# A change to a kernel

A Trainium2 kernel in raw Bass. Each change is traced through the code before it is run; then its result is given, and at the end why.

## The inputs

From the reference program:

~~~python
D_MODEL = 1024
BATCH = 1
SEQ = 512
DEPTH = 2
DEC_BATCH = 8
DEC_SEQ = 4
PAST_LEN = 4096
PAGE_SIZE = 128
POOL_WIDTH = 256
POOL_WINDOWS = (2, 4, 8, 16)
POOL_GROUPS = 4
POOL_GROUP_DIM = POOL_WIDTH // POOL_GROUPS
POOL_HIST = max(POOL_WINDOWS) - 1
CONV_WIDTH = 256
CONV_K = 31
CONV_HIST = CONV_K - 1
N_HEADS = 8
QK_NOPE = 64
QK_ROPE = 32
V_HEAD = 64
Q_LORA = 192
KV_LORA = 128
ROPE_BASE = 10000.0
Q_BLOCK = 128
SCONV_WIDTH = 256
SCONV_K = 3
SCONV_HIST = SCONV_K - 1
N_BRANCH = 4
IN_COLS = POOL_WIDTH + 2 * CONV_WIDTH + Q_LORA + KV_LORA + QK_ROPE + 3 * SCONV_WIDTH + N_BRANCH * D_MODEL
N_GROUPS = 4
EXPERTS_PER_GROUP = 4
N_EXPERTS = N_GROUPS * EXPERTS_PER_GROUP
TOP_K = 2
D_FF_EXPERT = 256
ALPHA = (2 * DEPTH) ** 0.25
BETA = (8 * DEPTH) ** -0.25
LN_EPS = 1e-5
RMS_EPS = 1e-6
kernel_name = 'hybrid_pool_conv_mla_shortconv_hmoe_step'
~~~

The reference program's inputs, by name, type and shape:

~~~text
x_prompt: float32 [1, 512, 1024]
x_sample: float32 [8, 4, 1024]
cache_ckv: float32 [2, 320, 128, 128]
cache_krope: float32 [2, 320, 128, 32]
state_pool: float32 [2, 8, 15, 256]
state_conv: float32 [2, 8, 30, 256]
state_sconv: float32 [2, 8, 2, 256]
page_table: int32 [8, 32]
ln1_g: float32 [2, 1024]
ln1_b: float32 [2, 1024]
ln2_g: float32 [2, 1024]
ln2_b: float32 [2, 1024]
w_in: float32 [2, 1024, 5984]
pool_w: float32 [2, 4, 64, 64]
pool_scale: float32 [2, 256]
conv_w: float32 [2, 31, 256]
conv_b: float32 [2, 256]
conv_ln_g: float32 [2, 256]
conv_ln_b: float32 [2, 256]
q_norm_g: float32 [2, 192]
kv_norm_g: float32 [2, 128]
w_uq: float32 [2, 192, 768]
w_uk: float32 [2, 128, 8, 64]
w_uv: float32 [2, 128, 8, 64]
sconv_w: float32 [2, 3, 256]
p_pool: float32 [2, 256, 1024]
p_conv: float32 [2, 256, 1024]
p_attn: float32 [2, 512, 1024]
p_sconv: float32 [2, 256, 1024]
w_o: float32 [2, 1024, 1024]
router_g: float32 [2, 1024, 4]
router_g_b: float32 [2, 4]
router_e: float32 [2, 1024, 16]
router_e_b: float32 [2, 16]
exp_w_gate: float32 [2, 16, 1024, 256]
exp_w_up: float32 [2, 16, 1024, 256]
exp_w_down: float32 [2, 16, 256, 1024]
~~~

## The kernel

This version passes the check below. Parts that the changes do not touch are left out, as marked.

~~~python
from contextlib import ExitStack
import concourse.bass as bass
from concourse import mybir
ALU = mybir.AluOpType
ACT = mybir.ActivationFunctionType
AX = mybir.AxisListType
F32 = mybir.dt.float32
I32 = mybir.dt.int32
P = 128
D = 1024
KD = D // P
SEQ = 512
# ... lines 13 to 23 left out
NH, NOPE, ROPE, VH = 8, 64, 32, 64
# ... lines 25 to 49 left out
def due(k, sem, n):
    return sem, k.base.get(sem.num, 0) + n
# ... lines 52 to 54 left out
    def step(self, ins):
        ins.then_inc(self.sem, 1)
        self.n += 1
# ... lines 58 to 63 left out
def slot(k, pos, tiles, width):
    return k.ring[:, pos % SLOTS, 0:tiles * width].rearrange("p (k n) -> p k n", k=tiles)
def fill(k, sp, pos, tiles, width, src):
    before = [p for p in range(pos) if p not in POS_SKIP]
# ... lines 68 to 70 left out
    sp.dma_start(slot(k, pos, tiles, width), src).then_inc(k.w_in[pos % SLOTS], 16)
# ... lines 72 to 93 left out
def load_start(k):
    nc = k.nc
    @nc_block(nc)
    def _(block):
# ... lines 98 to 106 left out
        def _(act):
            act.dma_start(k.ident[:], k.d["c_ident"]).then_inc(k.z_out, 16)
# ... lines 109 to 114 left out
            act.dma_start(k.pages[:], pt.broadcast_to([P, DB * NPAGE])).then_inc(k.s_const, 16)
# ... lines 116 to 144 left out
        def _(pe):
            pe.wait_ge(*due(k, k.z_out, 16))
            for u in range(8):
                pe.wait_ge(*due(k, k.s_x[u // 2], 16))
                for j in range(4):
                    f = 4 * (u % 2) + j
                    t = nc.tensor.transpose(k.ps[:, u, j * P:(j + 1) * P], k.xin[:, u // 2, f * P:(f + 1) * P], k.ident[:])
                t.then_inc(k.s_xt, 1)
            pe.wait_ge(*due(k, k.s_x[4], 32))
            for h in range(2):
                pe.wait_ge(*due(k, k.s_xc, h + 1))
                for f in range(KD):
                    t = nc.tensor.transpose(k.ps[:, h, f * HS:(f + 1) * HS], k.xins[0:HS, h, f * P:(f + 1) * P],
                                            k.ident[0:HS, 0:HS])
# ... lines 159 to 181 left out
def first_index(k, dve):
    nc = k.nc
    dve.wait_ge(*due(k, k.s_const, 16 * 10))
    for q in range(8):
        pages = k.pages[:].rearrange("p (n q) -> p n q", q=8)[:, :, q]
        mine = k.pick[:, q:q + 1].broadcast_to([P, DB * LOADS])
# ... lines 188 to 210 left out
    for name, at, n in ROWS:
        queue.dma_start(k.prow[at:at + n, :], d[name][one].rearrange("a (c p) -> (a c) p", p=P)).then_inc(k.s_prm, 16)
    for at, lo, n, out in ((40, 0, P, 0), (41, P, QL - P, 0), (41, 0, 2 * P - QL, QL - P)):
# ... lines 214 to 225 left out
def project(k, l, n2):
    nc, d, ps = k.nc, k.d, k.ps
    @nc_block(nc)
    def _(block):
        @block.sync
        def _(sp):
# ... lines 232 to 237 left out
            for t, r in ((0, P), (1, QL - P)):
                src = d["w_uq"][one, t * P:t * P + r, :].rearrange("a p (h n) -> p (a h) n", h=NH)
                sp.dma_start(k.wuqn[0:r, t].rearrange("p (h n) -> p h n", h=NH), src[:, :, 0:NOPE]).then_inc(k.s_prm2, 16)
                sp.dma_start(k.wuqr[0:r, t].rearrange("p (h n) -> p h n", h=NH), src[:, :, NOPE:NOPE + ROPE]).then_inc(k.s_prm2, 16)
# ... lines 242 to 248 left out
            sp.dma_start(k.rbias[:, 0:NG], d["router_g_b"][one].broadcast_to([P, NG])).then_inc(k.s_prm2, 16)
            sp.dma_start(k.rbias[:, NG:NG + NE], d["router_e_b"][one].broadcast_to([P, NE])).then_inc(k.s_prm2, 16)
# ... lines 251 to 320 left out
        def _(pe):
            pe.wait_ge(*due(k, k.s_prm, 16 * 14))
            nc.tensor.transpose(ps[:, 0, 272:315], k.prow[0:43, :], k.ident[0:43, 0:43])
            for c in range(2):
                nc.tensor.transpose(ps[:, 0, 315 + c * TAPS:315 + (c + 1) * TAPS], k.crow[0:TAPS, c * P:(c + 1) * P], k.ident[0:TAPS, 0:TAPS])
            pe.wait_ge(*due(k, k.s_hist, 64))
            for c in range(2):
                nc.tensor.transpose(ps[:, 0, c * 120:(c + 1) * 120], k.hpool[0:120, c * P:(c + 1) * P], k.ident[0:120, 0:120])
                nc.tensor.transpose(ps[:, 0, 240 + c * 16:256 + c * 16], k.hsc[0:16, c * P:(c + 1) * P], k.ident[0:16, 0:16])
                for g in range(2):
                    t = nc.tensor.transpose(ps[:, 1, c * 240 + g * 120:c * 240 + (g + 1) * 120],
                                            k.hconv[0:120, g, c * P:(c + 1) * P], k.ident[0:120, 0:120])
# ... lines 333 to 352 left out
            for c in range(2):
                for s, (src, hist) in enumerate(((k.up_p, POOLH), (k.glu_p, CONVH))):
                    t = nc.tensor.transpose(ps[0:hist, 2, s * 256 + c * P:s * 256 + (c + 1) * P], src[:, c, SEQ:SEQ + hist], k.ident[:])
# ... lines 356 to 358 left out
                t = nc.tensor.transpose(ps[0:SCH, 3, c * P:(c + 1) * P], k.v_p[:, c, SEQ:SEQ + SCH], k.ident[:])
            t.then_inc(k.a_mm, 1)
            pe.wait_ge(*due(k, k.a_evac, 15))
            for s in range(2):
                for h in range(2):
                    for c in range(2):
                        t = nc.tensor.transpose(ps[0:HS, 4 + s, h * 256 + c * P:h * 256 + (c + 1) * P], k.kcat[:, s, c, h, :], k.ident[:])
            t.then_inc(k.a_mm, 1)
            pe.wait_ge(*due(k, k.a_evac, 16))
            for h in range(2):
                for c in range(2):
                    t = nc.tensor.transpose(ps[0:HS, 6, h * 256 + c * P:h * 256 + (c + 1) * P], k.kcat[:, 2, c, h, :], k.ident[:])
# ... lines 371 to 443 left out
def load_cache(k, pool, s, which=range(4)):
# ... lines 445 to 447 left out
        at = bass.IndirectOffsetOnAxis(ap=k.idx[:, row:row + 1], axis=0)
# ... lines 449 to 457 left out
def attend(k, l):
    nc, d, ps = k.nc, k.d, k.ps
    TURNS = 4 * 4
    S, T, O = 0, 4, 6
# ... lines 462 to 465 left out
    def width(i):
        return (i // 4 + 1) * P
    @nc_block(nc)
    def _(block):
# ... lines 470 to 489 left out
        def _(pool):
# ... lines 491 to 499 left out
            for g in range(2):
                keys = prompt(k.krp[NOPE:HEADK])[:, None].broadcast_to([ROPE, 4, 2, HP])
                nc.gpsimd.tensor_copy(k.k96[NOPE:HEADK, 4 * g:4 * g + 4].rearrange("p n (h t) -> p n h t", h=2), keys).then_inc(k.b_kk, 1)
            pool.wait_ge(*due(k, k.b_kk, 2))
# ... lines 504 to 508 left out
        def _(act):
            s = nc.scalar
            def take(name):
                act.wait_ge(*due(k, k.b_mm, B_AT[name] + 1))
# ... lines 513 to 549 left out
            taken(s.copy(k.vh[:, 2:4], bank("vv1")))
# ... lines 551 to 553 left out
            for i in range(TURNS + 2):
                if i < TURNS:
# ... lines 556 to 558 left out
                    for e in range(2):
                        s.activation(k.prob[:, i % 3, e, 0:width(i)], ps[:, S + 2 * (i % 2) + e, 0:width(i)], ACT.Exp, bias=k.nm[:, i, e:e + 1],
                                     scale=k.rqp[:, i // 4:i // 4 + 1], accum_out=k.sm[:, i, e:e + 1]).then_inc(k.c_exp, 1)
                j = i - 2
                if j >= 0:
                    if j >= 1:
                        act.wait_ge(*due(k, k.c_v, j))
                    for e in range(2):
                        act.wait_ge(*due(k, k.c_t, 2 * j + e + 1))
                        s.copy(k.probT[:, e, 0:width(j)], ps[:, T + e, 0:width(j)]).then_inc(k.c_pt, 1)
        @block.vector
        def _(dve):
            ch = Chain(k, dve, k.b_chD)
            v = nc.vector
            def take(name):
                dve.wait_ge(*due(k, k.b_mm, B_AT[name] + 1))
# ... lines 575 to 593 left out
            ch.step(v.reciprocal(k.rq[:], k.rq[:]))
# ... lines 595 to 598 left out
            ch.step(v.reciprocal(k.rk[:], k.rk[:]))
# ... lines 600 to 602 left out
            ch.step(v.reciprocal(k.rc[:], k.rc[:]))
            ch.settle()
            for c in range(2):
                ch.step(v.tensor_tensor(k.yc[:, c], k.yc[:, c], k.rc[:], ALU.mult))
            ch.settle()
            v.tensor_copy(k.stat[:, 1:2], k.eps[:, 0:1]).then_inc(k.b_z, 1)
            for t in range(2):
                take(f"qr{t}")
                taken(v.tensor_copy(k.qr[:, t], both(f"qr{t}")))
            for t in range(2):
                take(f"rot{t}")
                taken(v.tensor_tensor((k.t1, k.t2)[t][:], both(f"rot{t}"), flat(k.sin), ALU.mult))
                dve.wait_ge(*due(k, k.b_D, b_taken("D", B_AT[f"qr{t}"] + 1)))
                ch.step(v.tensor_tensor(k.qr[:, t], k.qr[:, t], flat(k.cos), ALU.mult))
            take("ql")
            taken(v.tensor_tensor(k.qs.rearrange("p b (n t) -> p b n t", t=DS), bank("ql")[:, 0, 0:NH * 32].rearrange("p (n b t) -> p b n t", n=NH, t=DS),
                                  k.rq[:, 4:36].rearrange("p (b t) -> p b t", t=DS)[:, :, None, :].broadcast_to([P, DB, NH, DS]), ALU.mult))
            ch.settle()
            dve.wait_ge(*due(k, k.b_D, b_taken("D", B_AT["rot1"] + 1)))
            for t in range(2):
                turned = (k.t1, k.t2)[t]
                ch.step(v.tensor_tensor(k.qrs[:, t], k.qr[:, t, :, HP:HN], turned[:, :, HP:HN], ALU.add))
                for j in range(4):
                    r = slice(32 * j, 32 * j + 32)
                    i = v.tensor_tensor(prompt(k.q96[NOPE:HEADK, 4 * t + j]), prompt(k.qr[r, t]), prompt(turned[r]), ALU.add)
                    if j < 3:
                        ch.step(i)
                    else:
                        i.then_inc(k.b_qr, 1)
            ch.settle()
            take("vv0")
            taken(v.tensor_copy(k.vh[:, 0:2], bank("vv0")))
            take("krn")
            v.tensor_copy(k.krn[:], bank("krn")[:, 0, 0:128].rearrange("p (i n) -> p i n", i=4)).then_inc(k.b_kr, 1)
            taken(v.tensor_copy(k.krs[0:HS], bank("krn")[0:HS, 1, 0:64].rearrange("p (i n) -> p i n", i=2)))
            take("qdr")
            dve.wait_ge(*due(k, k.b_zero, 1))
            for j in range(4):
                r = slice(32 * j, 32 * j + 32)
                src = bank("qdr")[r, 0, 0:256].rearrange("p (n h b t) -> p h b n t", n=NH, h=2, b=4)[:, :, j]
# ... lines 643 to 660 stand in the diff
                dve.wait_ge(*due(k, k.c_s, i + 1))
                s = ps[:, S + 2 * (i % 2):S + 2 * (i % 2) + 2, :]
                ch.step(v.tensor_tensor(s[:, :, w - P:w], s[:, :, w - P:w], k.cmask[:, None, :].broadcast_to([P, 2, P]), ALU.add))
                ch.settle()
# ... lines 665 to 676 stand in the diff
            m = nc.tensor
            def buffer(name):
                u = B_AT[name]
                if u >= 4:
                    engine = B_UNITS[u - 4][-1]
                    pe.wait_ge(*due(k, k.b_A if engine == "A" else k.b_D, b_taken(engine, u - 3)))
            def made(ins):
                ins.then_inc(k.b_mm, 1)
            def halves(name, terms):
                buffer(name)
                for h in range(2):
                    for n, (w, x) in enumerate(terms):
                        i = m.matmul(bank(name)[:, h, 0:HN], w, x[:, h], start=(n == 0), stop=(n == len(terms) - 1))
                made(i)
            def queries(i):
                halves(f"qn{i}", [(k.wuqn[:, t, i * P:(i + 1) * P], k.qa[:, t]) for t in range(2)])
            pe.wait_ge(*due(k, k.s_prm2, 16 * 14))
            halves("krr", [(k.sel[:, 2 * P:3 * P], k.qa[:, 1])])
            halves("kro", [(k.rotrep[:], k.qa[:, 1])])
            buffer("qss")
            for i in range(4):
                for t in range(2):
                    m.matmul(bank("qss")[:, 0, i:i + 1], columns(k.sqq[:, t], i // 2, i % 2), k.ones[:, 0:1], start=(t == 0), stop=(t == 1))
            for t in range(2):
                i = m.matmul(bank("qss")[:, 1, 0:32], k.ones[:], k.sqq[:, t, :, HP:HN], start=(t == 0), stop=(t == 1))
            made(i)
            halves("kss", [(k.ones[:], k.sqk[:])])
            halves("cmean", [(k.ones[:], k.y[:, c]) for c in range(2)])
            buffer("wuk")
            for i in range(4):
                t = m.transpose(bank("wuk")[:, 0, i * P:(i + 1) * P], k.wuk[:, i * P:(i + 1) * P], k.ident[:])
            made(t)
            queries(0)
            queries(1)
            pe.wait_ge(*due(k, k.b_sq, 1))
            halves("cvar", [(k.ones[:], k.sqc[:, c]) for c in range(2)])
            queries(2)
# ... lines 714 to 721 left out
            for h in range(NH):
# ... lines 723 to 730 left out
                    t = m.matmul(bank(f"kn{i}")[:, h, 0:HP], k.wuk[:, i * P:(i + 1) * P], k.ckvT[:, h, 0:HP], start=True, stop=True)
                made(t)
            for i in range(2):
                buffer(f"vv{i}")
                for h in range(2):
                    t = m.matmul(bank(f"vv{i}")[:, h, :], columns(k.ckvT, i, h), k.wuv[:], start=True, stop=True)
                made(t)
            buffer("ckvn")
            for i in range(4):
                m.transpose(bank("ckvn")[:, 0, i * P:(i + 1) * P], columns(k.ckvT, i // 2, i % 2), k.ident[:])
            for h in range(2):
                t = m.transpose(bank("ckvn")[0:HS, 1, h * P:(h + 1) * P], k.ckvT[:, h, HP:HN], k.ident[:])
            made(t)
            buffer("krn")
            pe.wait_ge(*due(k, k.b_kr, 1))
            for i in range(4):
                m.transpose(bank("krn")[:, 0, i * 32:(i + 1) * 32], columns(k.krp[0:32], i // 2, i % 2), k.ident[0:32, 0:32])
            for h in range(2):
                t = m.transpose(bank("krn")[0:HS, 1, h * 32:(h + 1) * 32], k.krp[0:32, h, HP:HN], k.ident[0:32, 0:32])
            made(t)
            buffer("qdr")
            pe.wait_ge(*due(k, k.b_qr, 2))
            for h in range(NH):
                t = m.matmul(bank("qdr")[:, 0, h * 32:(h + 1) * 32], k.sel[:, (h % 4) * P:(h % 4 + 1) * P], k.qrs[:, h // 4], start=True, stop=True)
            made(t)
            pe.wait_ge(*due(k, k.b_A, b_taken("A", len(B_UNITS))))
            pe.wait_ge(*due(k, k.b_D, b_taken("D", len(B_UNITS))))
            pe.wait_ge(*due(k, k.b_kk, 2))
            def scores(i):
                qb, pair = i // 4, i % 4
                if i >= 2:
                    pe.wait_ge(*due(k, k.c_exp, 2 * (i - 1)))
                for e in range(2):
                    t = m.matmul(ps[:, S + 2 * (i % 2) + e, 0:width(i)], columns(k.q96[0:HEADK, 2 * pair + e], qb // 2, qb % 2),
                                 k.k96[0:HEADK, 2 * pair + e, 0:width(i)], start=True, stop=True)
                t.then_inc(k.c_s, 1)
            def values(j):
                qb, pair = j // 4, j % 4
# ... lines 769 to 793 stand in the diff
                if 0 <= i - 3:
# ... lines 795 to 803 stand in the diff
    def quadrant(b):
        return slice(32 * b, 32 * b + 32)
    @nc_block(nc)
    def _(block):
        @block.sync
        def _(sp):
            for x in k.prompt_sems:
                sp.sem_clear(x)
            sp.wait_ge(*due(k, k.d_pv, 2 * (STEPS - BUFS) + 2))
            fill_branch(k, l, sp, 0, 0)
        @block.gpsimd
        def _(pool):
            def line_up(u):
                s, g = u // 2, u % 2
                if g == 0:
                    for b in range(4):
                        pool.wait_ge(*due(k, k.c_inr[(s % BUFS) * 4 + b], 16 * (s // BUFS + 1)))
                if u >= 2:
                    pool.wait_ge(*due(k, k.d_krt, u - 1))
                nc.gpsimd.tensor_copy(k.krl[:, g].rearrange("p j (b c) -> p b j c", b=4),
                                      k.ckr[:, s % BUFS, :, g * P:(g + 1) * P].rearrange("p b (j c) -> p b j c", c=ROPE)).then_inc(k.d_krl, 1)
            for u in range(4):
                line_up(u)
            for s in range(BUFS, STEPS):
                line_up(2 * s - 2)
                pool.wait_ge(*due(k, k.d_pv, 2 * (s - BUFS) + 2))
                load_cache(k, pool, s, range(0, 2))
                line_up(2 * s - 1)
                pool.wait_ge(*due(k, k.d_pv, 2 * (s - BUFS) + 3))
                load_cache(k, pool, s, range(2, 4))
            line_up(UNITS - 2)
            line_up(UNITS - 1)
        @block.tensor
        def _(pe):
            m = nc.tensor
            def turn(u):
                s, g = u // 2, u % 2
                if u >= 1:
                    pe.wait_ge(*due(k, k.d_krc, u))
                pe.wait_ge(*due(k, k.d_krl, u + 1))
                for j in range(4):
                    t = m.transpose(ps[:, KR, j * P:(j + 1) * P], k.krl[:, g, j, :], k.ident[:])
                t.then_inc(k.d_krt, 1)
                for b in range(4):
# ... lines 848 to 851 left out
                    for j in range(4):
                        t = m.transpose(ps[:, b % 2, j * P:(j + 1) * P], k.ckv[:, s % BUFS, b, (4 * g + j) * P:(4 * g + j + 1) * P], k.ident[:])
                    t.then_inc(k.d_kt, 1)
            def scores(u):
# ... lines 856 to 859 left out
                m.matmul(ps[:, S + u % 2, :], k.qbd[:, half, :], k.krT[:, u % 2, :], start=True, stop=False, skip_group_check=True)
                pe.wait_ge(*due(k, k.d_kcA, 2 * u + 2))
                pe.wait_ge(*due(k, k.d_kcD, 2 * u + 2))
                for b in range(4):
                    t = m.matmul(ps[quadrant(b), S + u % 2, :], k.qs[:, 4 * half + b, :], k.kT[:, u % 2, b, :], start=False, stop=True, skip_group_check=True)
                t.then_inc(k.d_s, 1)
            def turn_probs(u):
# ... lines 867 to 869 left out
                for j in range(4):
                    t = m.transpose(ps[:, PT, j * P:(j + 1) * P], k.prob2[:, u % 2, j * P:(j + 1) * P], k.ident[:])
                t.then_inc(k.d_pt, 1)
            def values(u):
# ... lines 874 to 876 left out
                for j in range(4):
                    for b in range(4):
                        t = m.matmul(ps[quadrant(b), V, 0:P], k.pT[:, u % 2, j, quadrant(b)], k.ckv[:, s % BUFS, b, (4 * g + j) * P:(4 * g + j + 1) * P],
                                     start=(j == 0), stop=(j == 3), skip_group_check=True)
                t.then_inc(k.d_pv, 1)
            def finish(h):
                pe.wait_ge(*due(k, k.d_fin, h + 1))
                m.transpose(ps[:, MISC, 0:P], k.outs[:, h, :], k.ident[:]).then_inc(k.d_ft, 1)
            m.transpose(ps[:, MISC, 32:32 + HS], k.nmask[0:HS, 0:4].rearrange("p b q -> p (b q)"), k.ident[0:HS, 0:HS])
            for h in range(2):
                for b in range(4):
                    out = ps[quadrant(b), MISC, h * HS:(h + 1) * HS]
                    m.matmul(out, k.qs[:, 4 * h + b, :], k.ckvT[:, h, HP:HN], start=True, stop=False, skip_group_check=True)
                    t = m.matmul(out, k.qbd[:, h, quadrant(b)], k.krnew[:, h, :], start=False, stop=True, skip_group_check=True)
# ... lines 891 to 893 left out
            for h in range(2):
                t = m.transpose(ps[0:HS, MISC, 2 * P + h * P:2 * P + (h + 1) * P], k.pn[:, h, :], k.ident[:])
            t.then_inc(k.d_pnt, 1)
            pe.wait_ge(*due(k, k.d_pnc, 1))
            for h in range(2):
                for b in range(4):
                    t = m.matmul(ps[quadrant(b), V, h * P:(h + 1) * P], k.pnT[0:HS, h, quadrant(b)], k.ckvs[0:HS, h, :], start=True, stop=True, skip_group_check=True)
# ... lines 901 to 940 left out
        def _(dve):
# ... lines 942 to 967 left out
            def gather_values(u):
# ... lines 969 to 973 left out
                if i == STEPS - 1:
                    ch.settle()
                    ch.step(v.reciprocal(k.sums[:, h, 0:1], k.sums[:, h, 0:1]))
# ... lines 977 to 979 left out
            def finish(h):
                dve.wait_ge(*due(k, k.d_ft, h + 1))
                v.tensor_copy(k.lat[:, :, h, :].rearrange("p n (b t) -> p b n t", t=DS),
                              ps[:, MISC, 0:P].rearrange("p (b n t) -> p b n t", b=4, n=NH)).then_inc(k.d_lat, 1)
# ... lines 984 to 1010 left out
def merge(k, l):
    nc, d, ps = k.nc, k.d, k.ps
# ... lines 1013 to 1030 left out
    def _(block):
# ... lines 1032 to 1038 left out
        def _(pe):
            m = nc.tensor
            def product(out, w, x, first):
                for f in range(H):
                    t = m.matmul(out, w[:, f, :], x[:, f, :], start=(first and f == 0), stop=(f == H - 1), skip_group_check=True)
# ... lines 1044 to 1052 left out
            for i in range(4):
                for e in range(2):
                    t = m.matmul(ps[64 * e:64 * e + 64, 7, i * 32:(i + 1) * 32], k.wuv[:, (2 * i + e) * VH:(2 * i + e + 1) * VH], k.lat[:, 2 * i + e],
                                 start=True, stop=True, skip_group_check=True)
# ... lines 1057 to 1208 left out
def norm_shift(dve, v, k, ch, s, i, r):
    dve.wait_ge(*due(k, s.sd, i + 1))
    ch.step(v.reciprocal(k.rn[0:r, i, 0:1], k.rn[0:r, i, 0:1]))
    ch.settle()
    v.scalar_tensor_tensor(k.rn[0:r, i, 1:2], k.mv[0:r, i, 0:1], -1.0, k.rn[0:r, i, 0:1], ALU.mult, ALU.mult).then_inc(s.rs, 1)
# ... lines 1214 to 1216 left out
def norm_apply(act, nc, k, s, i, r, out=None):
    x = k.x1[0:r, i, :]
    act.wait_ge(*due(k, s.rs, i + 1))
    nc.scalar.activation(x if out is None else out, x, ACT.Identity, scale=k.rn[0:r, i, 0:1], bias=k.rn[0:r, i, 1:2]).then_inc(s.z, 1)
def experts(k, l, n1, n2):
    nc, d, ps = k.nc, k.d, k.ps
# ... lines 1223 to 1231 left out
        at = set_of(g) * WSET
# ... lines 1233 to 1240 left out
    def _(block):
        @block.sync
        def _(sp):
# ... lines 1244 to 1249 left out
            if l:
                for n, name in enumerate(("ln2_g", "ln2_b")):
                    sp.dma_start(k.lnq[:, n, :], d[name][bass.ds(l - 1, 1)].broadcast_to([P, D])).then_inc(k.m_ln2, 16)
            for n, name in enumerate(("ln1_g", "ln1_b")):
                sp.dma_start(k.lnp[:, n, :], d[name][one].broadcast_to([P, D])).then_inc(k.m_ln, 16)
# ... lines 1255 to 1283 left out
            if last:
                sp.wait_ge(*due(k, k.m_dn, max(place(g) for g in USES if set_of(g) == WSETS) + 1))
                for n, name in enumerate(("ln2_g", "ln2_b")):
                    sp.dma_start(k.lnp[:, n, :], d[name][one].broadcast_to([P, D])).then_inc(k.m_ln2, 16)
# ... lines 1288 to 1372 left out
        def _(pe):
            m = nc.tensor
            def mix(i):
# ... lines 1376 to 1378 left out
                for f in range(KD):
# ... lines 1380 to 1384 left out
                    else:
                        for q in range(4):
                            t = m.matmul(ps[r * q:r * q + r, 2 * (i % 2), 0:256], merged[:, f, c:c + r], w[:, f % 2, 256 * q:256 * q + 256],
                                         start=(f == 0), stop=(f == KD - 1), skip_group_check=True)
                t.then_inc(k.m_wo, 1)
            def turn1(i):
# ... lines 1391 to 1394 left out
                for f in range(KD):
                    t = m.transpose(ps[:, 4 + f // 4, (f % 4) * P:(f % 4) * P + r], k.xg[0:r, i % 2, f * P:(f + 1) * P], k.ident[0:r, 0:r])
# ... lines 1397 to 1419 left out
            def keep_warm(n):
                for _ in range(n):
                    m.matmul(ps[:, 3, :], k.ident[:], k.sel[:], start=True, stop=True)
# ... lines 1423 to 1437 left out
            def turn(t):
# ... lines 1439 to 1442 left out
                for f in range(KD):
                    i = m.transpose(ps[:, 4 + f // 4, (f % 4) * P:(f % 4 + 1) * P], x[:, f, :], k.ident[:])
# ... lines 1445 to 1450 left out
            def gate_up(t):
# ... lines 1452 to 1458 left out
                for f in range(KD):
                    for r, g in parts(ORDER[t]):
                        i = m.matmul(ps[r, 6 + t % 2, :], k.xgT[:, t % 2, f, r], gate_up_of(g)[:, f], start=(f == 0), stop=(f == KD - 1),
                                     skip_group_check=True)
                i.then_inc(k.m_gu, 1)
            def turn_h(t):
# ... lines 1465 to 1467 left out
                for j in range(2):
                    i = m.transpose(ps[:, 2, j * P:(j + 1) * P], k.h[:, t % 2, j * P:(j + 1) * P], k.ident[:])
                i.then_inc(k.m_ht, 1)
            def down(t):
# ... lines 1472 to 1477 left out
                for j in range(2):
                    for half in range(2):
                        for r, g in parts(ORDER[t]):
                            i = m.matmul(ps[r, half, :], k.hT[:, t % 2, j, r], down_of(g)[:, j, 512 * half:512 * half + 512], start=(j == 0), stop=(j == 1),
                                         skip_group_check=True)
# ... lines 1483 to 1494 left out
            for i, (c, r) in enumerate([] if last else TOKENS):
# ... lines 1496 to 1498 left out
                for f in range(KD):
                    t = m.transpose(ps[:, 4 + 2 * (i % 2) + f // 4, (f % 4) * P:(f % 4) * P + r], k.x1[0:r, i, f * P:(f + 1) * P], k.ident[0:r, 0:r])
# ... lines 1501 to 1573 left out
        def _(dve):
            v = nc.vector
            ch = Chain(k, dve, k.m_chain)
            def step(ins):
                ch.step(ins)
                ch.settle()
            step(v.memset(k.lg[:], 0.0))
            T20 = [P, KD, NG + NE]
            step(v.tensor_tensor(k.rb[:], k.router[:], k.prm[:, 3 * KD:4 * KD, None].broadcast_to(T20), ALU.mult))
            v.tensor_reduce(k.brow[:], k.rb.rearrange("p f c -> p c f"), AX.X, ALU.add).then_inc(k.m_gr, 1)
            step(v.tensor_tensor(k.router[:], k.router[:], k.prm[:, 2 * KD:3 * KD, None].broadcast_to(T20), ALU.mult))
# ... lines 1585 to 1605 left out
            def spread(t, shape):
                return t[:, :, None].broadcast_to(shape)
            T5, T80 = [P, 5, 4], [P, 5, NE]
            dve.wait_ge(*due(k, k.m_lg, 5))
            ch.step(v.tensor_tensor(k.lg[:, 0:4], ps[:, 6, 0:80].rearrange("p (i c) -> p i c", c=20),
                                    k.rbias[:, None, :].broadcast_to([P, 4, 20]), ALU.add))
# ... lines 1612 to 1616 left out
            step(v.tensor_tensor(k.g1[:], k.g1[:], k.rank[:, None, :].broadcast_to(T5), ALU.mult))
# ... lines 1618 to 1620 left out
            step(v.tensor_tensor(k.far.rearrange("p i (g j) -> p i g j", g=NG), el, k.g1[:, :, :, None].broadcast_to([P, 5, NG, EPG]), ALU.mult))
            ch.step(v.tensor_reduce(k.es[:], k.far.rearrange("p i (g j) -> p i j g", g=NG), AX.X, ALU.add))
            step(v.tensor_tensor(k.g1[:], k.g1[:], spread(k.valid, T5), ALU.mult))
            def first(best, hot, n):
                step(v.tensor_reduce(best, k.es[:], AX.X, ALU.max))
                step(v.tensor_tensor(hot[:], k.es[:], spread(best, T5), ALU.is_equal))
                step(v.tensor_tensor(hot[:], hot[:], k.rank[:, None, :].broadcast_to(T5), ALU.mult))
# ... lines 1628 to 1630 left out
                ch.step(v.tensor_tensor(out, k.g1[:, :, :, None].broadcast_to([P, 5, NG, EPG]),
                                        hot[:, :, None, :].broadcast_to([P, 5, NG, EPG]), ALU.mult))
# ... lines 1633 to 1644 left out
            step(v.reciprocal(k.gw[:], k.gw[:]))
            dve.wait_ge(*due(k, k.m_ra, 2))
            step(v.tensor_scalar(b1, k.e2[:], 1.0, None, ALU.add))
            step(v.reciprocal(b1, b1))
# ... lines 1649 to 1656 left out
            step(v.tensor_tensor(k.over[:], k.over[:], k.bits[:, 2:3].broadcast_to([P, NE]), ALU.logical_shift_right))
# ... lines 1658 to 1661 left out
            step(v.scalar_tensor_tensor(k.far[:], pos, float(CAP), k.off[:, None, :].broadcast_to(T80), ALU.is_ge, ALU.mult))
            step(v.tensor_tensor(k.addr[:], pos, k.far[:], ALU.add))
            step(v.tensor_tensor(k.addr[:], k.addr[:], k.first_e[:, None, :].broadcast_to(T80), ALU.add))
            flat_hot = k.hot.rearrange("p n i e -> p n (i e)")
            step(v.tensor_tensor(flat_hot, flat_hot, k.addr.rearrange("p i e -> p (i e)")[:, None, :].broadcast_to([P, 2, 5 * NE]), ALU.mult))
            step(v.tensor_reduce(k.slotf[:], k.hot[:], AX.X, ALU.add))
            step(v.tensor_copy(k.sloti[:], k.slotf[:]))
            ch.step(v.tensor_tensor(k.tile_i[:], k.sloti[:], k.bits[:, None, 0:1].broadcast_to([P, 2, 5]), ALU.logical_shift_right))
            step(v.tensor_tensor(k.sloti[:], k.sloti[:], k.bits[:, None, 1:2].broadcast_to([P, 2, 5]), ALU.bitwise_and))
            tile = k.tile_i.rearrange("p n i -> p (n i)")
            step(v.tensor_tensor(k.into[:], k.iota_t[:, None, :].broadcast_to([P, 10, TILES]), tile[:, :, None].broadcast_to([P, 10, TILES]), ALU.is_equal))
            ch.step(v.tensor_tensor(k.sent.rearrange("p n i c t -> p (n i) c t"), k.into[:, :, None, :].broadcast_to([P, 10, 3, TILES]),
                                    k.meta.rearrange("p n i c -> p (n i) c")[:, :, :, None].broadcast_to([P, 10, 3, TILES]), ALU.mult))
            for n in range(2):
                ch.settle()
                v.tensor_tensor(k.here[:, n], k.iota_p[:, None, :].broadcast_to([P, 5, P]),
                                k.sloti[:, n, :, None].broadcast_to([P, 5, P]), ALU.is_equal).then_inc(k.m_slot, 1)
            step(v.tensor_tensor(k.cmp[:], k.iota_u[:, :, None].broadcast_to([P, MORE, NE]), a[:, None, 8:8 + NE].broadcast_to([P, MORE, NE]), ALU.is_ge))
# ... lines 1680 to 1750 left out
def build(nc, dram):
# ... lines 1752 to 1754 left out
    with ExitStack() as ctx:
# ... lines 1756 to 1758 left out
        k.ps = ctx.enter_context(nc.psum_tensor("ps", [P, 8, 512], F32))
# ... lines 1760 to 1762 left out
        space = sb("space", [P, STREAM + ARENA])
        stream, arena = space[:, 0:STREAM], space[:, STREAM:STREAM + ARENA]
        k.ring = stream[:, 0:SLOTS * SLOT].rearrange("p (s n) -> p s n", s=SLOTS)
        k.ident, k.ones, k.rot = sb("ident", [P, P]), sb("ones", [P, P]), sb("rot", [P, P])
        k.rotrep, k.sel = sb("rotrep", [P, P]), sb("sel", [P, 4 * P])
        k.cos, k.sin, k.pcnt = sb("cos", [P, N]), sb("sin", [P, N]), sb("pcnt", [P, 2, 2, HN])
        k.cmask, k.nmask = sb("cmask", [P, P]), sb("nmask", [HS, DB, 32])
        k.row, k.pages, k.idx = sb("row", [P, 1 + 4 + 8]), sb("pages", [P, DB * NPAGE], I32), sb("idx", [P, DB * LOADS], I32)
        k.idxf, k.idxt, k.pick = sb("idxf", [P, DB * LOADS]), sb("idxt", [P, DB * LOADS]), k.row[:, 5:13]
        k.rank = k.row[:, 1:5]
        k.eps, k.par = sb("eps", [P, 2]), sb("par", [P, 44 + 2 * TAPS])
        k.prm, taps = k.par[:, 0:43], k.par[:, 43:43 + 2 * TAPS].rearrange("p (c t) -> p c t", c=2)
        k.cw, k.sw = taps[:, :, 0:CONVK], taps[:, :, CONVK:TAPS]
        k.fifth = sb("fifth", [P, 4352])
        k.wuqn = k.fifth[:, 0:1024].rearrange("p (t n) -> p t n", t=2)
        k.wuqr = k.fifth[:, 1024:1536].rearrange("p (t n) -> p t n", t=2)
        k.wuk = k.fifth[:, 1536:2048]
        k.tail = k.fifth[0:CONVH, 2048:2816].rearrange("p (s n) -> p s n", s=3)
        k.stail = k.fifth[0:HS, 2816:4352].rearrange("p (s h n) -> p s h n", s=3, h=2)
        k.wuv, k.poolw = sb("wuv", [P, NH * VH]), sb("poolw", [P, 2, P])
        k.router, k.rbias = sb("router", [P, KD, NG + NE]), sb("rbias", [P, NG + NE])
        k.stat = sb("stat", [P, 2])
        at = 0
        def take(*shape):
            nonlocal at
            size = 1
            for x in shape:
                size *= x
            assert at + size <= ARENA, (at, shape)
            t = arena[:, at:at + size]
            at += size
            if len(shape) == 1:
                return t
            names = "abcd"[:len(shape)]
            return t.rearrange(f"p ({' '.join(names)}) -> p {' '.join(names)}", **dict(zip(names, shape)))
        k.xin, k.xins = take(4, D), take(2, D)
        at = 0
        k.pooled, k.y, k.dd = take(2, 2, HN), take(2, 2, HN), take(2, 2, HN)
        k.ckvT, k.ckvn, k.ckvs, k.krn, k.krs = take(2, HN), take(4, P), take(2, P), take(4, 32), take(2, 32)
        k.aa, k.bb, k.yc = k.pooled, k.y, k.y
        shared = at
# ... lines 1804 to 1811 stand in the diff
        at = shared + 4 * 2 * HN
        k.q96, k.k96 = take(NH, 2, HN), take(NH, 512)
        k.vh, k.qs, k.qbd, k.krnew = take(4, 512), take(DB, 32), take(2, P), take(2, HS)
        work = at
        k.qa, k.kva, k.sqk, k.qr = take(2, 2, HN), take(1, 2, HN), take(2, HN), take(2, 2, HN)
        k.krp, k.qrs = take(2, HN), take(2, 2, HS)
        at = work + 3 * 2 * 512 + 2 * 512 + 4 * 32
        k.rqp, k.nrq, k.rq = take(4), take(4), take(36)
        at = queries + 4 * 2 * HN
        k.sqc, k.rk, k.rc = take(2, 2, HN), take(2, HN), take(2, HN)
        at = work - 2 * 2 * HN - DB * 32 - 2 * P - 2 * HS
        k.sqq = take(2, 2, HN)
        at = shared
        k.up_p, k.up_s = take(2, POOLH + SEQ), take(2, DB, POOLH + DS)
        k.wp, k.ws = [take(POOLH + SEQ) for _ in range(2)], [take(DB, POOLH + DS) for _ in range(2)]
        k.glu_p, k.glu_s = take(2, CONVH + SEQ), take(2, DB, CONVH + DS)
        k.v_p, k.v_s = take(2, SCH + SEQ), take(2, DB, SCH + DS)
        k.ga, k.gb = take(2, 2, HN), take(2, 2, HN)
        early = at
        k.cg, k.hh, k.cv = (take(2, 2, HN) for _ in range(3))
        k.kcat = take(3, 2, 2, HS)
        assert at <= work - 2 * 2 * HN - DB * 32 - 2 * P - 2 * HS
        at = early
        k.hpool, k.hconv, k.hsc, k.prow, k.crow = take(256), take(2, 256), take(256), take(P), take(256)
        at = work
        k.prob, k.probT = take(3, 2, 512), take(2, 512)
        k.mx, k.nm, k.sm, k.rs = (take(16, 2) for _ in range(4))
        at = work
        k.krT, k.prob2, k.pT, k.outs = take(2, 512), take(2, 512), take(2, 4, P), take(2, P)
        k.pnT, k.maskT, k.sn, k.pn = take(2, P), take(HS), take(2, HS), take(2, HS)
        k.mxs, k.nmx, k.sums, k.fade, k.top = take(2, 9), take(2, 9), take(2, 9), take(2, 8), take(UNITS)
        at = queries
        k.kT, k.krl = take(2, 4, 512), take(2, 4, P)
        k.ckv = stream[:, 0:BUFS * 4 * 8 * P].rearrange("p (s b n) -> p s b n", s=BUFS, b=4)
        k.ckr = stream[:, BUFS * 4 * 8 * P:BUFS * 4 * 10 * P].rearrange("p (s b n) -> p s b n", s=BUFS, b=4)
        at = queries + 4 * 2 * HN
        k.merged, k.sg = take(KD, 2, HN), take(2, 2, 2, HN)
        k.part, k.spare, late = take(3, HN), take(4 * P), take(2, KD // 2, HN)
        at = queries
# ... lines 1851 to 1854 left out
        at = WSETS * WSET - STREAM
        k.lnp = take(2, D)
        assert at <= queries + 4 * 2 * HN
        at = queries + 4 * 2 * HN
        k.h, k.hT, k.sgf, k.out = take(2, FF), take(2, 2, P), take(2, FF), take(2, D)
        assert at <= queries + 4 * 2 * HN + KD * 2 * HN
        at = queries + 4 * 2 * HN
        k.cmp, k.here, k.into, k.sent = take(MORE, NE), take(2, 5, P), take(10, TILES), take(2, 5, 3, TILES)
        at = queries + 4 * 2 * HN + KD * 2 * HN
        k.x1 = take(5, D)
        at = queries + 4 * 2 * HN + 2 * FF + 2 * 2 * P + 2 * FF + 2 * D
# ... lines 1866 to 1868 left out
        k.gm, k.r1, k.gw, k.e2 = (take(5) for _ in range(4))
        k.b12, k.slotf, k.hot, k.which, k.off = take(2, 5), take(2, 5), take(2, 5, NE), take(MORE), take(NE)
        k.both, k.addr, k.far, k.none = take(5, NE), take(5, NE), take(5, NE), take(MORE)
        k.rb, k.brow = take(KD, NG + NE), take(NG + NE)
        k.wt, k.bn, k.mv, k.rn = take(TILES), take(2, 2, 6), take(5, 2), take(5, 2)
        staged = k.xT.rearrange("p f h n -> p (f h n)")
        k.xgT, k.xg = staged[:, 0:2 * D].rearrange("p (s k n) -> p s k n", s=2, k=KD), staged[:, 2 * D:4 * D].rearrange("p (s n) -> p s n", s=2)
        k.x1T = k.xT.rearrange("p f h n -> p (f h n)")[:, 0:2 * D].rearrange("p (s k n) -> p s k n", s=2, k=KD)
        k.pairs = space[:, WSETS * WSET - 10 * D:WSETS * WSET].rearrange("p (i c n) -> p i c n", i=5, c=2)
        assert WSETS * WSET - 10 * D >= SLOTS * SLOT
        k.lnq = space[:, 5 * SLOT:6 * SLOT].rearrange("p (c n) -> p c n", c=2)
        k.seen, k.run = sb("seen", [P, 6, NE]), sb("run", [P, 2, 8 + NE])
        k.valid, k.before = sb("valid", [P, 5]), sb("before", [P, P])
        k.first_e, k.iota_u, k.more_e, k.wrow = sb("first_e", [P, NE]), sb("iota_u", [P, MORE]), sb("more_e", [P, NE]), sb("wrow", [P, 1])
        k.iota_p, k.iota_t, k.bits = sb("iota_p", [P, P]), sb("iota_t", [P, TILES]), sb("bits", [P, 3], I32)
        k.sloti, k.tile_i = sb("sloti", [P, 2, 5], I32), sb("tile_i", [P, 2, 5], I32)
        k.over = sb("over", [P, NE], I32)
        k.wids, k.ids = sb("wids", [P, MORE], I32), sb("ids", [P, TILES, 2], I32)
        k.meta = sb("meta", [P, 2, 5, 3])
        k.x_rows = nc.dram_tensor("x_rows", [N, D], F32, kind="Internal").ap()
        k.x1_rows = nc.dram_tensor("x1_rows", [N, D], F32, kind="Internal").ap()
        k.y_rows = nc.dram_tensor("y_rows", [2 * N, D], F32, kind="Internal").ap()
        k.gate_table = d["exp_w_gate"].rearrange("l e (p k) n -> (l e p) (k n)", k=KD)
        k.up_table = d["exp_w_up"].rearrange("l e (p k) n -> (l e p) (k n)", k=KD)
        k.down_table = d["exp_w_down"].rearrange("l e (p j) n -> (l e p) (j n)", j=2)
        k.n_pool = d["cache_ckv"].shape[1]
        k.ckv_table = d["cache_ckv"].rearrange("l n (r j) c -> (l n r) (j c)", j=8)
        k.kr_table = d["cache_krope"].rearrange("l n (r j) c -> (l n r) (j c)", j=8)
        def sem(name):
            return ctx.enter_context(nc.semaphore(name))
        k.base, k.per_layer = {}, []
        def layer(name, count):
            k.per_layer.append((sem(name), count))
            return k.per_layer[-1][0]
        k.s_const, k.s_set, k.s_xt, k.s_xc, k.s_idx, k.s_rows, k.z_out = sem("s_const"), sem("s_set"), sem("s_xt"), sem("s_xc"), sem("s_idx"), sem("s_rows"), sem("z_out")
        k.s_x = [sem(f"s_x{i}") for i in range(5)]
        k.w_free = layer("w_free", 38)
        k.s_hist, k.s_prm, k.s_prm2, k.s_out, k.s_kept = layer("s_hist", 64), layer("s_prm", 224), layer("s_prm2", 224), layer("s_out", 624), layer("s_kept", 32)
# ... lines 1907 to 1913 stand in the diff
        k.d_kcA, k.d_kcD, k.d_s, k.d_m, k.d_exp = layer("d_kcA", 32), layer("d_kcD", 32), layer("d_s", 16), layer("d_m", 18), layer("d_exp", 16)
        k.d_fade, k.d_pt, k.d_ptc, k.d_pv, k.d_o = layer("d_fade", 16), layer("d_pt", 16), layer("d_ptc", 16), layer("d_pv", 16), layer("d_o", 17)
        k.d_pn, k.d_pnt, k.d_pnc, k.d_pvn, k.d_fin = layer("d_pn", 2), layer("d_pnt", 1), layer("d_pnc", 1), layer("d_pvn", 1), layer("d_fin", 2)
        k.d_ft, k.d_lat, k.d_chain, k.d_krl = layer("d_ft", 2), layer("d_lat", 2), layer("d_chain", 55), layer("d_krl", 16)
        k.e_cm, k.e_c, k.e_g, k.e_sg, k.e_p = layer("e_cm", 1), layer("e_c", 1), layer("e_g", 80), layer("e_sg", 64), layer("e_p", 32)
        k.e_mg, k.e_t = layer("e_mg", 32), layer("e_t", 24)
        k.e_k, k.e_a, k.e_s, k.e_x = layer("e_k", 48), layer("e_a", 48), layer("e_s", 64), layer("e_x", 4)
        k.m_ln, k.m_res, k.m_wo, k.m_wid = layer("m_ln", 32), layer("m_res", 160), layer("m_wo", 5), layer("m_wid", 1)
        k.m_tail = layer("m_tail", 1)
        k.m_gr, k.m_br = k.s_x[2], k.s_x[3]
        k.per_layer += [(k.m_gr, 1), (k.m_br, 1)]
        k.m_lg, k.m_r, k.m_ra, k.m_chain, k.m_hot = layer("m_lg", 5), layer("m_r", 2), layer("m_ra", 2), layer("m_chain", 107), layer("m_hot", 1)
        k.m_pos, k.m_slot, k.m_back, k.m_ids, k.m_ln2 = layer("m_pos", 1), layer("m_slot", 2), layer("m_back", 1), layer("m_ids", 1), sem("m_ln2")
        k.m_rows = [layer(f"m_rows{i}", 32) for i in range(5)]
        k.m_xt, k.m_xtc, k.m_gu, k.m_sg, k.m_h = layer("m_xt", TILES), layer("m_xtc", TILES), layer("m_gu", TILES), layer("m_sg", TILES), layer("m_h", TILES)
        k.m_ht, k.m_htc, k.m_dn, k.m_yA, k.m_yD = layer("m_ht", TILES), layer("m_htc", TILES), layer("m_dn", TILES), layer("m_yA", TILES), layer("m_yD", TILES)
        loads = [sum(set_of(e) == i for e in range(NE)) for i in range(WSETS + 2)]
        k.w_gu = [layer(f"w_gu{i}", 32 * loads[i]) for i in range(WSETS)] + [k.s_x[4], k.s_x[0]]
        k.w_dn = [layer(f"w_dn{i}", 16 * loads[i]) for i in range(WSETS)] + [k.s_x[1], k.s_xc]
        for i in (WSETS, WSETS + 1):
            k.per_layer += [(k.w_gu[i], 32 * loads[i]), (k.w_dn[i], 16 * loads[i])]
        k.w_in = [layer(f"w_in{i}", n) for i, n in enumerate((112, 96, 96, 96, 112, 96, 112))]
        k.c_in = [sem(f"c_in{i}") for i in range(BUFS * 4)]
        k.c_inr = [sem(f"c_inr{i}") for i in range(BUFS * 4)]
        k.pool_sems = k.c_in + k.c_inr
        assert [s.num for s in k.pool_sems] == list(range(k.c_in[0].num, k.c_in[0].num + len(k.pool_sems)))
        k.g_in, k.y_out = k.pool_sems[0:2], k.pool_sems[2:4]
        k.o_in = [k.pool_sems[4 + 2 * i:6 + 2 * i] for i in range(WSETS + 2)]
        k.prompt_sems = [k.c_s, k.c_t, k.c_v, k.c_m, k.c_exp, k.c_on, k.c_pt, k.c_ct, k.c_cc]
        n1, n2 = Tiles(), Tiles()
        n1.mv, n1.sd, n1.rs, n1.z, n1.x = (layer(f"n1_{name}", 5) for name in ("mv", "sd", "rs", "z", "x"))
        n1.t, n1.c, n1.r, n1.st = layer("n1_t", 5), layer("n1_c", 5), layer("n1_r", 5), k.pool_sems[16]
        n2.mv, n2.sd, n2.rs, n2.z, n2.x, n2.t, n2.c = k.prompt_sems[0:7]
        n2.p = k.prompt_sems[8]
        k.m_y4, k.m_y = k.prompt_sems[5], k.prompt_sems[7]
        k.m_td = k.prompt_sems[7]
        norms = (n1, n2)
# ... lines 1951 to 1973 left out
def constants():
# ... lines 1975 to 1995 left out
    nmask = np.full((HS, DB, NH, DS), NEG, f)
# ... lines 1997 to 2022 left out
~~~

## The check

Each version is built for the chip and then run in the instruction-level simulator with its race detector on. The run must end, and the outputs must be finite and agree with the reference within bounds. A version can fail by a data race, a semaphore race, a deadlock, NaN or inf, wrong values, a read of memory that it has not written, or a refusal by the build. The simulator fills memory that was never written with NaN and refuses most reads of bytes that still belong to an earlier tile.

## Change 1, to the kernel above

~~~diff
--- before.py
+++ after.py
@@ -643,18 +643,15 @@
                 size = k.rq[r, 4:36].rearrange("p (h b t) -> p h b t", h=2, b=4)[:, :, j, None, :].broadcast_to([32, 2, NH, DS])
                 i = v.tensor_tensor(k.qbd[r, :, 32 * j:32 * j + 32].rearrange("p h (n t) -> p h n t", n=NH), src, size, ALU.mult)
             taken(i)
-            def block_out(qb):
-                dve.wait_ge(*due(k, k.c_exp, 8 * qb + 8))
-                n = 4 * qb
-                ch.step(v.reciprocal(k.rs[:, n:n + 4], k.sm[:, n:n + 4]))
+            def divide(i):
+                dve.wait_ge(*due(k, k.c_exp, 2 * i + 2))
+                ch.step(v.reciprocal(k.rs[:, i, :], k.sm[:, i, :]))
                 ch.settle()
-                dve.wait_ge(*due(k, k.c_v, n + 4))
-                if qb >= 2:
-                    dve.wait_ge(*due(k, k.c_ct, qb - 1))
-                v.tensor_tensor(k.oq[:, qb % 2].rearrange("p (n c) -> p n c", c=VH), ps[:, O + qb % 2, :].rearrange("p (n c) -> p n c", c=VH),
-                                k.rs[:, n:n + 4].rearrange("p i e -> p (i e)")[:, :, None].broadcast_to([P, NH, VH]), ALU.mult).then_inc(k.c_on, 1)
+                for e in range(2):
+                    p = k.prob[:, i % 3, e, 0:width(i)]
+                    v.tensor_scalar(p, p, k.rs[:, i, e:e + 1], None, ALU.mult).then_inc(k.c_on, 1)
             def block_keep(qb):
-                dve.wait_ge(*due(k, k.c_ct, qb + 1))
+                dve.wait_ge(*due(k, k.c_v, 4 * qb + 4))
                 v.tensor_copy(columns4(k.cc, qb), ps[:, O + qb % 2, :].rearrange("p (i n) -> p i n", i=4)).then_inc(k.c_cc, 1)
             for i in range(TURNS):
                 w = width(i)
@@ -665,12 +662,12 @@
                 ch.step(v.tensor_reduce(k.mx[:, i, :], s[:, :, 0:w], AX.X, ALU.max))
                 ch.settle()
                 v.tensor_scalar(k.nm[:, i, :], k.mx[:, i, :], k.nrq[:, i // 4:i // 4 + 1], None, ALU.mult).then_inc(k.c_m, 1)
+                if i >= 1:
+                    divide(i - 1)
                 if i % 4 == 3 and i >= 7:
-                    block_out(i // 4 - 1)
-                if i % 4 == 1 and i >= 9:
-                    block_keep(i // 4 - 2)
+                    block_keep(i // 4 - 1)
+            divide(TURNS - 1)
             block_keep(2)
-            block_out(3)
             block_keep(3)
         @block.tensor
         def _(pe):
@@ -769,25 +766,20 @@
                 pe.wait_ge(*due(k, k.c_pt, 2 * j + 2))
                 if qb >= 2 and pair == 0:
                     pe.wait_ge(*due(k, k.c_cc, qb - 1))
-                for e in range(2):
-                    n = 2 * pair + e
-                    for b in range(qb + 1):
-                        t = m.matmul(ps[:, O + qb % 2, n * VH:(n + 1) * VH], k.probT[:, e, b * P:(b + 1) * P], k.vh[:, b, n * VH:(n + 1) * VH],
-                                     start=(b == 0), stop=(b == qb))
+                for b in range(qb + 1):
+                    for e in range(2):
+                        n = 2 * pair + e
+                        t = m.matmul(ps[VH * e:VH * e + VH, O + qb % 2, pair * P:(pair + 1) * P], k.vh[:, b, n * VH:(n + 1) * VH],
+                                     k.probT[:, e, b * P:(b + 1) * P], start=(b == 0), stop=(b == qb), skip_group_check=True)
                 t.then_inc(k.c_v, 1)
             def turn(j):
                 for e in range(2):
-                    pe.wait_ge(*due(k, k.c_exp, 2 * j + e + 1))
+                    pe.wait_ge(*due(k, k.c_on, 2 * j + e + 1))
                     if j >= 1:
                         pe.wait_ge(*due(k, k.c_pt, 2 * j - 1 + e))
                     for b in range(j // 4 + 1):
                         t = m.transpose(ps[:, T + e, b * P:(b + 1) * P], k.prob[:, j % 3, e, b * P:(b + 1) * P], k.ident[:])
                     t.then_inc(k.c_t, 1)
-            def block_turn(qb):
-                pe.wait_ge(*due(k, k.c_on, qb + 1))
-                for i in range(4):
-                    t = m.transpose(ps[:, O + qb % 2, i * P:(i + 1) * P], k.oq[:, qb % 2, i * P:(i + 1) * P], k.ident[:])
-                t.then_inc(k.c_ct, 1)
             for i in range(TURNS + 3):
                 if i < TURNS:
                     scores(i)
@@ -795,9 +787,6 @@
                     values(i - 3)
                 if 0 <= i - 2 < TURNS:
                     turn(i - 2)
-                if i % 4 == 0 and i >= 8:
-                    block_turn(i // 4 - 2)
-            block_turn(3)
 def attend_sample(k, l):
     nc, ps = k.nc, k.ps
     KR, S, PT, V, MISC = 2, 3, 5, 6, 7
@@ -1804,8 +1793,6 @@
         k.wukT, k.t1, k.t2 = take(NH, P), take(2, HN), take(2, HN)
         at = shared
         k.lat = take(NH, 2, HS)
-        at = shared
-        k.oq = take(2, 512)
         at = shared + 4 * 2 * HN
         k.cc = take(4, 2, HN)
         queries = at
@@ -1907,7 +1894,7 @@
         k.a_mm, k.a_evac, k.a_zero, k.a_done, k.a_chain = layer("a_mm", 19), layer("a_evac", 19), layer("a_zero", 5), layer("a_done", 2), layer("a_chain", 176)
         k.b_mm, k.b_A, k.b_D, k.b_zero, k.b_sq = layer("b_mm", 27), layer("b_A", 16), layer("b_D", 11), layer("b_zero", 1), layer("b_sq", 3)
         k.b_yc, k.b_z, k.b_qn, k.b_ckv, k.b_kr = layer("b_yc", 2), layer("b_z", 1), layer("b_qn", 2), layer("b_ckv", 1), layer("b_kr", 3)
-        k.b_qr, k.b_kk, k.b_chD = layer("b_qr", 2), layer("b_kk", 2), layer("b_chD", 51)
+        k.b_qr, k.b_kk, k.b_chD = layer("b_qr", 2), layer("b_kk", 2), layer("b_chD", 63)
         k.c_s, k.c_t, k.c_v, k.c_m, k.c_exp = sem("c_s"), sem("c_t"), sem("c_v"), sem("c_m"), sem("c_exp")
         k.c_on, k.c_pt, k.c_ct, k.c_cc = sem("c_on"), sem("c_pt"), sem("c_ct"), sem("c_cc")
         k.d_sn, k.d_krt, k.d_krc, k.d_kt = layer("d_sn", 1), layer("d_krt", 16), layer("d_krc", 16), layer("d_kt", 64)
~~~

### Trace

1. Hunks in order.
 - DVE: `block_out(qb)` (reciprocal of four turns, multiply into `k.oq`, `c_on`) becomes `divide(i)`. This takes a reciprocal of `k.sm[:, i, :]` and scales `k.prob[:, i % 3, e]` in place, with `c_on` rising twice per turn. `block_keep` now waits on `c_v` instead of `c_ct`.
 - DVE loop: `divide(i - 1)` in every turn from 1, `block_keep(i // 4 - 1)` at i = 7, 11, 15, then `divide(15)`, `block_keep(2)`, `block_keep(3)`.
 - PE: `values` swaps its operands and writes 64 partitions at `VH * e` of bank `O + qb % 2`. `turn` waits on `c_on`. `block_turn` and its calls go.
 - Arena: `k.oq` goes. The `b_chD` constant rises from 51 to 63.

2. Is the layout of the result still what `block_keep` copies? Formerly bank O held [query, head*64+c]. Transposing column block i put head 2i+e, dim c at partition 64e+c, with queries along columns i*128. The new matmul has stationary `k.vh[:, b, n*VH:(n+1)*VH]` [128 keys, 64] and moving `k.probT[:, e, b*P:(b+1)*P]` [128 keys, 128 queries]. It therefore gives [64 dims, 128 queries] at partitions 64e and columns pair*128, with n = 2*pair+e. That is the same place. The contraction is over keys in both operands, and b runs over qb+1 blocks, which is `width(j)`/128. The mapping agrees.

3. Is the output legal, and do the accumulation groups survive? M = 64 at start partition 0 or 64 is a column tile position that the Trainium skill's TensorE page allows. K = 128 starts at partition 0, and 128 columns fit a bank. For qb = 3 the order is b0e0 start, b0e1 start, b1e0, b1e1 and so on. Two groups are open in one bank, and each start could clear the other's bits. The Trainium skill's PSUM page says a start clears the bank only on the quadrants written: e=0 touches quadrants 0-1 and e=1 touches 2-3, so they are independent. Pair 1's start clears bits over pair 0's columns, but pair 0 is already complete and its data stays. Different column tiles may share a bank. Nothing is lost.

4. Does the division commute with the product? Row q of `prob` is scaled by 1/`sm[q, i, e]`. `prob` has queries on partitions, so the [P,1] scalar `k.rs[:, i, e:e+1]` is per query. The transpose follows the scaling because `turn(j)` waits `c_on` at 2j+e+1. The sum holds an exp of about 1 at the row's maximum, so it is not zero. The values match the old ones up to rounding.

5. Same-engine hazard: the reciprocal writes `k.rs` and the next instruction takes it as a scalar, which the VectorE page warns reads stale without a wait. `ch.settle()` stands between them, as it did in `block_out`. `k.sm` is read after `c_exp` reaches 2i+2, that is, after both exps of turn i.

6. `k.prob` has three slots and a new writer. Turn 3's exp overwrites slot 0 while turn 0's division or transpose may still be running. Lines 556-558 are left out, but printed ACT lines settle it. In ACT iteration 2, the copy with j = 0 waits `c_t` at 1 and then 2, which follow turn(0)'s transposes; these in turn follow `c_on` 1 and 2. Exp(3) comes in iteration 3. In general exp(i) follows the copy of i-3. For i = 15, the copy of 12 waits for `c_t` 26.

7. `k.probT`: the copy of j waits `c_v` at j, so values(j-1) has finished reading. The last matmul issued is the e=1, b=qb one, and it carries the increment. Matmuls complete in order, so both halves are done.

8. Could the new waits make a cycle? DVE iteration i needs scores(i), then exp(i-1), which needs only `c_m` from DVE iteration i-1 and ACT's earlier work.
 - First trips: PE iteration 2 runs scores(2), then turn(0) waiting `c_on` 2, which comes from divide(0) in DVE iteration 1.
 - Middle: DVE iteration 7's `block_keep(0)` needs `c_v` 4, values(3), in PE iteration 6. That needs `c_pt` 8 from ACT iteration 5, which needs turn(3) in PE iteration 5, which needs `c_on` 8 from DVE iteration 4. All of these are earlier. values(8) in PE iteration 11 needs `c_cc` 1 from DVE iteration 7. values(12) in PE iteration 15 needs `c_cc` 2 from DVE iteration 11, which needs values(7) in PE iteration 10.
 - End: DVE iteration 15 does divide(14) and then waits `c_v` 12, values(11), in PE iteration 14. PE iteration 17's turn(15) needs `c_on` 32 from divide(15). `block_keep(3)` needs `c_v` 16 from PE iteration 18. The chain runs out cleanly.

9. A duplicate shows here: i = 15 gives 15 // 4 - 1 = 2, so `block_keep(2)` runs twice and `c_cc` reaches 5 instead of 4. Does that hurt? Bank 6 is not written after values(11), since qb = 3 uses bank 7, so the second copy carries equal data. The printed waits on `c_cc` are for 1 and 2 only, met by blocks 0 and 1. All increments come from DVE in order, and `sem_clear` on `k.prompt_sems` in `attend_sample` resets the count. The two writes of `k.cc` have divide(15)'s settle between them on one FIFO engine. It is redundant work and no more.

10. `k.cc` is now written at turn 7 instead of 9. Both `k.cc` and `k.q96` begin at `shared + 4 * 2 * HN`, so cc[i] lies over q96 head i for i < 4. `columns4(k.cc, 0)` overwrites block 0's queries of heads 0-3. Their last readers, scores 0 and 1, precede values(3) on PE, whose `c_v` 4 is awaited. Later scores read other columns. The same holds for blocks 1 to 3, with waits at 8, 12 and 16. No live query is lost.

11. PSUM: DVE reads bank 6 after `c_v` 4 while PE writes bank 7. PE returns to bank 6 only after `c_cc` 1, and to bank 7 after `c_cc` 2. The T banks 4 and 5 keep their `c_pt` waits. No two engines meet in O.

12. Counts: the chain had four reciprocals from `block_out` and now has sixteen, so 51 - 4 + 16 = 63, the new constant. `c_on` (32) and `c_ct` (0) are plain semaphores in `prompt_sems`, without a per-layer count. `k.oq` vanishes with its uses in `block_out` and `block_turn`; `at` is reset right after, so no offset moves.

13. Weighing: layout, bits, waits and counts hold. The riskiest new access is the in-place scaling of `k.prob` against ACT's reuse of the slot and PE's transpose. It is closed by `pe.wait_ge(*due(k, k.c_on, 2 * j + e + 1))` together with ACT's `c_t` wait. The repeated `block_keep(2)` is harmless on the printed lines. The forecast is a pass, with a small residue for an unseen wait on `c_cc`.

Verdict before the run: it passes the check (chance of passing: 90 in 100).

### Result

The version passed the check. It also gave the right result on a Trainium2 chip.

## Why change 1 passed

A near version failed with a data race:

~~~text
RaceCondition: Single-core race (core 0)
READ(space) without proper synchronization with prior op WRITE(space) which is DVE instruction #1050, but this READ is only synchronized with DVE instructions through #1047.
Prior Instruction I-8818 : DVE Reciprocal wait:S[b_A]>=17 out=[dt.float32@space_set+37576:[[37888, 128], [1, 36]]] in=[dt.float32@space_set+37576:[[37888, 128], [1, 36]]]  update:S[b_chD]++1
[cut]
~~~

From that version to this one:

~~~diff
--- before.py
+++ after.py
@@ -1895,5 +1895,5 @@
         k.b_mm, k.b_A, k.b_D, k.b_zero, k.b_sq = layer("b_mm", 27), layer("b_A", 16), layer("b_D", 11), layer("b_zero", 1), layer("b_sq", 3)
         k.b_yc, k.b_z, k.b_qn, k.b_ckv, k.b_kr = layer("b_yc", 2), layer("b_z", 1), layer("b_qn", 2), layer("b_ckv", 1), layer("b_kr", 3)
-        k.b_qr, k.b_kk, k.b_chD = layer("b_qr", 2), layer("b_kk", 2), layer("b_chD", 51)
+        k.b_qr, k.b_kk, k.b_chD = layer("b_qr", 2), layer("b_kk", 2), layer("b_chD", 63)
         k.c_s, k.c_t, k.c_v, k.c_m, k.c_exp = sem("c_s"), sem("c_t"), sem("c_v"), sem("c_m"), sem("c_exp")
         k.c_on, k.c_pt, k.c_ct, k.c_cc = sem("c_on"), sem("c_pt"), sem("c_ct"), sem("c_cc")
~~~

The place most easily broken is the chain semaphore's per-layer count. `Chain.step` raises `k.b_chD` by 1, and waits go through `due`, which adds `k.base`. `divide` runs one reciprocal for each of 16 turns where `block_out` ran 4, so a layer now makes 51 - 4 + 16 = 63 increments. `layer("b_chD", 63)` says so.

The near version differs only in keeping 51. Its message shows a second-layer instruction: `S[b_A]>=17` is `layer("b_A", 16)` plus 1. There the semaphore would already stand at 63 while the base is 51, so the first 12 chain targets, 52 to 63, are met before the layer's own steps run (the code that advances the base and the body of `settle` are left out, so this is likely rather than printed). The unprotected write is the in-place reciprocal of 36 columns, `v.reciprocal(k.rq[:], k.rq[:])`. A later read is synchronised only through DVE #1047, not #1050. The reader is cut from the message; it is likely a DVE instruction after the next settle. In the old kernel 51 was the whole count of a layer, with the 4 reciprocals of `block_out` among its steps.

The rule is from the code and the message. The VectorE page agrees that program order alone does not make a same-engine read safe.

The new data path holds through `c_on` before the transposes and `c_t` before ACT's copy, which precedes slot reuse.

The trace in hindsight. Step 12 decided it: 51 - 4 + 16 = 63 recounts correctly, and the near version shows that this constant carries the case. The step did not say what a wrong count would do in the second layer. Step 9 is right that `block_keep(2)` runs twice (i = 15 and after the loop), giving five `c_cc` increments; the passing simulator run and the chip run show no harm from it here. Steps 6 and 9 touch left-out lines: step 6 closes on printed ACT lines, while step 9 speaks only of the printed `c_cc` waits and leans on the unseen body of `settle`.

To carry over. When a change adds or removes chained steps in a layer that runs more than once, recount the increments against the declared per-layer count, because too small a base lets the next layer's waits pass before its own writes finish.
